# A change to a kernel

A Trainium2 kernel in raw Bass for eight cores. Each change is traced through the code before it is run; then its result is given, and at the end why.

## The inputs

From the reference program:

~~~python
D_MODEL = 1024
BATCH = 4
SEQ = 4096
DEPTH = 4
CHUNK = 64
N_A_LAYERS = DEPTH // 2
N_B_LAYERS = DEPTH - N_A_LAYERS
GMLP_BLOCK = 128
GMLP_WIDTH = D_MODEL
GMLP_GROUPS = 8
GMLP_GROUP_DIM = GMLP_WIDTH // GMLP_GROUPS
ATTN_HEADS = 16
HEAD_DIM = D_MODEL // ATTN_HEADS
LEFT_CHUNKS = 8
BAND_CHUNKS = LEFT_CHUNKS + 1
BAND = BAND_CHUNKS * CHUNK
REL_CLIP = 256
FFN_HIDDEN = 4 * D_MODEL
RMS_EPS = 1e-6
LN_EPS = 1e-5
NEG_INF = -1e30
def setup_inputs(seed: int = 0) -> dict:
    key = jax.random.key(seed)
    ks = jax.random.split(key, 16)
    nrm = jax.random.normal
    D, W, G, H = D_MODEL, GMLP_WIDTH, GMLP_GROUPS, ATTN_HEADS
    return {
        "x": nrm(ks[0], (BATCH, SEQ, D), jnp.float32),
        "norm_g": 1.0 + 0.1 * nrm(ks[1], (DEPTH, 4, D), jnp.float32),
        "a_w_in": nrm(ks[2], (N_A_LAYERS, D, 2 * W), jnp.float32) * D ** -0.5,
        "a_ln_g": 1.0 + 0.1 * nrm(ks[3], (N_A_LAYERS, W), jnp.float32),
        "a_ln_b": 0.02 * nrm(ks[4], (N_A_LAYERS, W), jnp.float32),
        "a_w_s": nrm(ks[5], (N_A_LAYERS, G, GMLP_BLOCK, GMLP_BLOCK), jnp.float32) * GMLP_BLOCK ** -0.5,
        "a_b_s": 1.0 + 0.1 * nrm(ks[6], (N_A_LAYERS, G, GMLP_BLOCK), jnp.float32),
        "a_w_out": nrm(ks[7], (N_A_LAYERS, W, D), jnp.float32) * W ** -0.5,
        "kv_norm_g": 1.0 + 0.1 * nrm(ks[8], (D,), jnp.float32),
        "w_k": nrm(ks[9], (D, D), jnp.float32) * D ** -0.5,
        "w_v": nrm(ks[10], (D, D), jnp.float32) * D ** -0.5,
        "b_w_q": nrm(ks[11], (N_B_LAYERS, D, D), jnp.float32) * D ** -0.5,
        "b_rel_bias": 0.5 * nrm(ks[12], (N_B_LAYERS, H, 2 * REL_CLIP + 1), jnp.float32),
        "b_w_o": nrm(ks[13], (N_B_LAYERS, D, D), jnp.float32) * D ** -0.5,
        "w_up": nrm(ks[14], (DEPTH, D, FFN_HIDDEN), jnp.float32) * D ** -0.5,
        "w_down": nrm(ks[15], (DEPTH, FFN_HIDDEN, D), jnp.float32) * FFN_HIDDEN ** -0.5,
    }
~~~

## The kernel

This version passes the check below. Parts that the changes do not touch are left out, as marked.

~~~python
from contextlib import ExitStack
import numpy as np
import concourse.bass as bass
import concourse.mybir as mybir
from concourse.bass_utils import run_bass_kernel_spmd
F32 = mybir.dt.float32
BF16 = mybir.dt.bfloat16
I32 = mybir.dt.int32
AF = mybir.ActivationFunctionType
ALU = mybir.AluOpType
FSLOTS = 3
MSLOTS = 2
RMS_EPS = 1e-6
LN_EPS = 1e-5
MASK = -1e30
HIGH = 3.0e38
TAIL = 2
SLOTS = [
    (None, [("load", 0), ("A", 0, 0)]),
    ((0, 0, 0), [("load", 1), ("A", 1, 0)]),
    ((1, 0, 0), [("A", 0, 1)]),
    ((0, 1, 0), [("A", 1, 1)]),
# ... lines 23 to 41 left out
TILES = [(0, 1, 2, 3), (0, 1), (2, 3)]
def mlp_steps(g, l, p):
    behind = []
    for j in range(32):
        if p:
            yield [("up", g, l, p, j, 0), ("up", g, l, p, j, 1)] + behind
            behind = [("upread", g, l, p, j)]
            continue
        for part in range(2):
            yield [("up", g, l, p, j, part)] + behind
            behind = [("upread", g, l, p, j)] if part else []
    for half in range(2):
        for s in range(4):
            for t in TILES[p]:
                for part in range(2):
                    yield [("down", g, l, p, half, s, t, part)] + behind
                    behind = [("downread", g, l, p, half, t)] if part and s == 3 else []
    yield behind
def prenorm_steps(norm):
    tiles = TILES[norm[3]]
    for t in tiles:
        yield 0.7, ("psq", norm, t)
    yield 0.5, ("pchain", norm, tiles[0], len(tiles))
    yield 0.9, ("phs", norm, tiles[0])
    for i, t in enumerate(tiles[1:]):
        yield (0.1 if i else 0.7), ("phs", norm, t)
        yield 0.6, ("ptr", norm, tiles[i])
    yield 0.7, ("ptr", norm, tiles[-1])
def postmlp_steps(g, l, p):
    yield 1.0, ("fchain", g, l, p)
    for t in TILES[p]:
        yield 0.7, ("fadd", g, l, p, t)
def join_steps(g, l, p, alone=False):
    norm = ("m", g, l, p)
    tiles = TILES[p]
    if alone:
        yield 0.0, ("gate", g, l, p, 0)
    for t in tiles:
        if alone:
            if t < 3:
                yield 0.0, ("gate", g, l, p, t + 1)
            yield 0.0, ("out", g, l, p, t)
        elif l < 2:
            yield (1.0 if t else 2.0), ("gate", g, l, p, t)
            yield 1.6, ("out", g, l, p, t)
        else:
            yield 1.0, ("out", g, l, p, t)
        yield 0.0, ("msq", g, l, p, t)
        yield 0.5, ("mmul", g, l, p, t)
        yield 0.0, ("mchain", g, l, p, t)
        yield 0.0, ("madd", g, l, p, t)
        if t > tiles[0]:
            yield 0.3, ("psq", norm, t - 1)
        if t == tiles[0] + 2:
            yield 0.3, ("pchain", norm, tiles[0], 2)
    if len(tiles) == 4:
        yield 0.3, ("phs", norm, 0)
        yield 0.3, ("phs", norm, 1)
    yield 0.7, ("psq", norm, tiles[-1])
    yield 0.7, ("pchain", norm, tiles[-2], 2)
    if len(tiles) == 4:
        yield 0.3, ("ptr", norm, 0)
    yield 0.3, ("phs", norm, tiles[-2])
    if len(tiles) == 4:
        yield 0.3, ("ptr", norm, 1)
    yield 0.3, ("phs", norm, tiles[-1])
    yield 0.5, ("ptr", norm, tiles[-2])
    yield 0.7, ("ptr", norm, tiles[-1])
def mixer_steps(parts, alone):
    for part in parts:
        kind, g = part[0], part[1]
        if kind == "store":
            yield from postmlp_steps(g, 3, part[2])
            for t in TILES[part[2]]:
# ... lines 116 to 123 left out
        if kind == "A":
# ... lines 125 to 130 left out
            for half in range(2):
                for t in range(4):
                    yield 0.8, ("v", g, l, half, t)
                    if half == 1:
                        yield 0.0, ("bn", g, l, t)
            yield 0.0, ("lnchain", g, l)
            for c in range(8):
                yield 1.0, ("u", g, l, c)
                if c % 2:
                    yield 0.0, ("lnid", g, l, c // 2)
            yield 0.0, ("bsrow", g, l)
            for t in range(4):
                yield 0.5, ("lnadd", g, l, t)
            yield from join_steps(g, l, 0, alone)
        if kind == "KV":
            yield from postmlp_steps(g, 1, 0)
            yield from prenorm_steps(("f", g, 1, 0))
            if g == 0:
                for t in range(4):
                    yield 0.0, ("x", 2, t)
            for c in range(8):
                yield 0.35, ("k", g, c)
            for half in range(2):
                for t in range(4):
                    yield 0.35, ("vv", g, half, t)
        if kind == "B":
            l, p = part[2:]
            tiles = TILES[p]
# ... lines 159 to 161 left out
            for h in range(2):
                yield 0.0, ("bias", g, l, p, h)
            if l == 3:
                yield from postmlp_steps(g, 2, p)
                yield from prenorm_steps(("f", g, 2, p))
            for c in range(8):
                yield 0.35, ("q", g, l, p, c)
            for n in range(items + 3):
                if n < items:
                    yield 0.0, ("S", g, l, p, n)
                    yield 0.0, ("sb", g, l, p, n)
                if n % nt == nt - 1 and n // nt + 2 < 16:
                    yield 0.0, ("bias", g, l, p, n // nt + 2)
                if 0 <= n - 2 < items:
                    yield 0.5, ("T", g, l, p, n - 2)
                if n < items:
                    yield (0.5 if n < 2 else 0.0), ("exp", g, l, p, n)
                if 0 <= n - 3:
                    yield 0.0, ("PV", g, l, p, n - 3)
                    if (n - 3) % 8 == 7:
                        yield 0.0, ("on", g, l, p, (n - 3) // 8)
            for t in tiles:
                yield (0.7 if t == tiles[0] else 0.3), ("oT", g, l, p, t)
            yield from join_steps(g, l, p)
def steps():
    for mlp, parts in SLOTS:
        left = list(mlp_steps(*mlp)) if mlp else []
        mixer = list(mixer_steps(parts, not mlp))
        total = sum(gap for gap, _ in mixer)
        most = 1.0 if any(part[0] == "B" for part in parts) else 1.25
        room = min(most, (len(left) - 2 * TAIL) / 2 / total) if total else 0.0
        if mlp:
            yield ("fgain",) + mlp
        at, done = 0.0, 0
        for gap, step in mixer:
            at += 2 * gap * room
            while done < min(int(at + 0.001), len(left)):
                yield from left[done]
                done += 1
            yield step
        for piece in left[done:]:
            yield from piece
def tcol(t):
    return slice(t * 128, (t + 1) * 128)
def columns(p):
    return slice(TILES[p][0] * 128, TILES[p][-1] * 128 + 128)
def item(p, n):
    return n // len(TILES[p]), TILES[p][n % len(TILES[p])]
def gains_of(norm):
    kind, g, l, p = norm
    if kind == "x":
        return 0, None
    if kind == "m":
        return (l * 4 + 2) * 8, None
    if l == 1:
        return 128, (64 if g >= 1 else None)
    return (l + 1) * 32, None
class Mark:
    def __init__(self, sem, table):
        self.sem, self.table, self.n = sem, table, 0
    def tick(self, *event):
        self.n += 1
        self.table[event] = self.n
        return self.sem, 1
    def at(self, *event):
        return self.sem, self.table.get(event, 1)
def build_program():
    tables = {}
    emit(bass.Bass("TRN2", target_bir_lowering=False, dynamic_dma_scratch_size=4096), tables)
    nc = bass.Bass("TRN2", target_bir_lowering=False, dynamic_dma_scratch_size=4096)
    emit(nc, tables)
    mybir.codegen_inst_isa_subclasses(nc)
    return nc
def emit(nc, tables):
    def dram(name, shape, kind="ExternalInput", dt=F32):
        return nc.dram_tensor(name, list(shape), dt, kind=kind).ap()
    x_d = dram("x", [2560, 1024])
    out_d = dram("out", [2048, 1024], kind="ExternalOutput")
    hm_d = dram("hm", [1, 512])
# ... lines 241 to 245 left out
    wsT_d = dram("wsT", [2, 128, 1024])
# ... lines 247 to 252 left out
    rb_d = dram("rb", [2, 16, 128, 640])
# ... lines 254 to 256 left out
    def sb(name, shape, dt):
        return nc.alloc_sbuf_tensor(name, list(shape), dt)
    hcur = [sb(f"hcur{i}", [128, 4, 1024], F32) for i in range(2)]
    KT = [sb(f"KT{i}", [128, 8, 512], BF16) for i in range(2)]
    VA = [sb(f"VA{i}", [128, 4, 1024], BF16) for i in range(2)]
# ... lines 262 to 269 left out
    L = sb("L", [128, 4160], F32)
# ... lines 271 to 278 left out
    stage = hidT[:, 0:16, :].rearrange("p j t -> p (j t)").bitcast(F32)
# ... lines 280 to 286 left out
    bsrow = L[:, 3072:3584].bitcast(BF16)
    sbias = [L[:, i * 640:(i + 1) * 640] for i in range(2)]
    bias = [L[:, 1280 + i * 640:1280 + (i + 1) * 640] for i in range(2)]
    P = [L[:, 2560 + i * 320:2560 + (i + 1) * 320].bitcast(BF16) for i in range(3)]
    PT = [L[:, 3520 + i * 320:3520 + (i + 1) * 320].bitcast(BF16) for i in range(2)]
    def raw0(lane, t):
        return hnT[lane][:, :, tcol(t)].bitcast(F32)
    def q_odd(g, l):
        return hnT[g % 2] if l == 2 else uT
    def vn(lane, t):
        return hnT[lane][:, 2 * t:2 * t + 2, :].rearrange("p c t -> p (c t)")
    PS = nc.alloc_psum_tensor("PS", [128, 4096], F32)
    def bank(b):
        return PS[:, b * 512:(b + 1) * 512]
    def bankT(b):
        return bank(b).bitcast(BF16).rearrange("p (c t) -> p c t", c=8)
# ... lines 303 to 309 left out
    def pre_cols(norm, t):
        if norm[0] == "m":
            return c_mid[t // 2], t % 2, 2, t // 2 * 2
        return c_pre, t, 4, TILES[norm[3]][0]
    fplan, mplan = [], []
    mlps, mixers, norms = [], [], []
    for step in steps():
# ... lines 317 to 333 left out
    def weights(kind, l, *s):
        if kind == "down":
            return wdn_d[l, 4 * s[0] + s[1]]
        w = {"up": wup_d, "in": win_d, "out": wout_d}[kind][l] if kind in ("up", "in", "out") else \
            {"q": wq_d, "o": wo_d}[kind][l - 2] if kind in ("q", "o") else {"k": wk_d, "v": wv_d}[kind]
        return w[s[0]]
    first = {("f", n): key not in fplan[:n] for n, key in enumerate(fplan)}
    first.update({("m", n): key not in mplan[:n] for n, key in enumerate(mplan)})
    f_kept, m_kept = list(dict.fromkeys(fplan)), list(dict.fromkeys(mplan))
    f_keep = nc.dram_tensor("f_keep", [len(f_kept), 128, 4096], BF16, kind="Internal").ap()
    m_keep = nc.dram_tensor("m_keep", [len(m_kept), 128, 4096], BF16, kind="Internal").ap()
    places = [slab[:, :, :] for slab in fslots + mslots]
    for i in range(2):
        places += [KT[i][:, :, :], VA[i][:, :, :].rearrange("p t (h c) -> p (t h) c", h=2)]
    ring = list(range(FSLOTS)) + list(range(FSLOTS + MSLOTS, len(places)))
    turns = [[] for _ in places]
    for n in range(6):
        turns[FSLOTS + n].append(("m", n))
    for n in range(len(fplan)):
        turns[ring[n % len(ring)] if n < 48 else n % FSLOTS].append(("f", n))
    for n in range(6, len(mplan)):
        turns[FSLOTS + n % MSLOTS].append(("m", n))
    place_of = {s: i for i, mine in enumerate(turns) for s in mine}
    after = {s: t for mine in turns for s, t in zip(mine, mine[1:])}
    def weights_of(s):
        return weights(*(fplan if s[0] == "f" else mplan)[s[1]])
    def kept(s):
        return f_keep[f_kept.index(fplan[s[1]])] if s[0] == "f" else m_keep[m_kept.index(mplan[s[1]])]
    def place(s):
        return places[place_of[s]]
    def flat(s):
        return place(s).rearrange("p a b -> p (a b)")
    def released(step):
        name, at = step[0], step[1:]
        return (name == "up" and at[3] % 4 == 3 and at[4] == 1) or (name == "down" and at[5:] == (TILES[at[2]][-1], 1)) or \
            (name in ("v", "vv") and at[-1] == 3) or (name in ("u", "k", "q") and at[-1] % 4 == 3) or \
            (name == "out" and at[3] == TILES[at[2]][-1])
    norm_before = dict(zip(norms[1:], norms))
# ... lines 372 to 376 left out
    mixer_before = dict(zip(mixers[1:], mixers))
    gmlps = [m[:2] for m in mixers if m[1] < 2]
    gmlp_before = dict(zip(gmlps[1:], gmlps))
    with ExitStack() as es:
        def sem(name):
            return es.enter_context(nc.semaphore(name))
        def mark(name):
            return Mark(sem(name), tables.setdefault(name, {}))
# ... lines 385 to 392 left out
        m_bias = [sem("bias0_in"), sem("bias1_in")]
        m_gT, m_id, m_hm = sem("gT_in"), sem("id_in"), sem("hm_in")
        m_ws = [sem("ws0_in"), sem("ws1_in")]
        p_up, p_down, p_tr = mark("pe_up"), mark("pe_down"), mark("pe_tr")
        p_v, p_u, p_gate, p_out = mark("pe_v"), mark("pe_u"), mark("pe_gate"), mark("pe_out")
# ... lines 398 to 403 left out
        a_k, a_vv, a_q = mark("act_k"), mark("act_vv"), mark("act_q")
        a_exp, a_oT = mark("act_exp"), mark("act_oT")
        d_set, d_self = mark("dve_set"), mark("dve_self")
        d_sqr, d_raw, d_rs, d_fadd, d_hn = mark("dve_sqr"), mark("dve_raw"), mark("dve_rs"), mark("dve_fadd"), mark("dve_hn")
        d_hq = mark("dve_hq")
        d_vn, d_gate, d_mul, d_madd = mark("dve_vn"), mark("dve_gate"), mark("dve_mul"), mark("dve_madd")
        d_sb, d_PT, d_on = mark("dve_sb"), mark("dve_PT"), mark("dve_on")
        block = es.enter_context(nc.Block())
        def arrived(s):
            i = place_of[s]
            mine = turns[i][:turns[i].index(s) + 1]
            casts = sum(first[t] for t in mine)
            return (m_cast[i], 16 * casts) if first[s] else (m_back[i], 16 * (len(mine) - casts))
        def stored(s):
            i = place_of[s]
            return m_stored[i], 16 * sum(first[t] for t in turns[i][:turns[i].index(s) + 1])
        def last_product(step):
            name, at = step[0], step[1:]
            mark = {"up": p_up, "down": p_down, "v": p_v, "vv": p_vv, "u": p_u, "k": p_k, "q": p_q, "out": p_out}[name]
            return mark.at(*(at[:4] if name == "up" else at[:6] if name == "down" else at))
        @block.sync
        def _(sp):
            used = {"f": 0, "m": 0}
            done = {"f": 0, "m": 0}
            def keep(kind):
                s = kind, used[kind]
                used[kind] += 1
                if first[s]:
                    sp.wait_ge(*arrived(s))
                    sp.dma_start(out=kept(s), in_=flat(s)).then_inc(m_stored[place_of[s]], 16)
            def load(kind, step):
                s = kind, done[kind]
                done[kind] += 1
                if s in after and not first[after[s]]:
                    sp.wait_ge(*last_product(step))
                    if first[s]:
                        sp.wait_ge(*stored(s))
                    sp.dma_start(out=flat(after[s]), in_=kept(after[s])).then_inc(m_back[place_of[s]], 16)
            out_done = {}
            for step in steps():
# ... lines 444 to 449 left out
                    keep("f")
                if (name in ("v", "vv") and at[-1] == 0) or (name in ("k", "u", "q") and at[-1] % 4 == 0):
                    keep("m")
                if name == "out" and at[3] == TILES[at[2]][0]:
                    keep("m")
                    keep("m")
                if name == "v" and step[1:] == (0, 0, 0, 0):
                    sp.dma_start(out=stage[0:1, 2176:2688], in_=hm_d[:, :]).then_inc(m_hm, 16)
                    for l in range(2):
                        sp.dma_start(out=stage[:, l * 1024:(l + 1) * 1024], in_=wsT_d[l]).then_inc(m_ws[l], 16)
                if name == "x":
                    g, t = step[1:]
                    lane = g % 2
                    if g == 2:
                        sp.wait_ge(*a_hs.at(("f", 0, 1, 0), t))
                    if g > 2:
                        sp.wait_ge(m_out[lane][t], 16 * out_done[lane])
                    sp.dma_start(out=hcur[lane][:, t, :], in_=x_d[g * 512 + t * 128:g * 512 + (t + 1) * 128, :]).then_inc(m_x[lane][t], 16)
                    if g == 0 and t == 0:
                        sp.dma_start(out=stage[:, 2048:2176], in_=id_d[:, :]).then_inc(m_id, 16)
                        sp.dma_start(out=gT[:, :], in_=gT_d[:, :]).then_inc(m_gT, 16)
                if name == "store":
                    g, p, t = step[1:]
                    lane = g % 2
                    out_done[lane] = (g + 1) // 2 if lane else g // 2
                    sp.wait_ge(*d_fadd.at(g, 3, p, t))
                    sp.dma_start(out=out_d[(g - 1) * 512 + t * 128:(g - 1) * 512 + (t + 1) * 128, :], in_=hcur[lane][:, t, :]).then_inc(m_out[lane][t], 16)
                if name == "fgain":
                    g, l, p = step[1:]
                    if (g, l, p) in mlp_before:
                        before = mlp_before[g, l, p]
                        sp.wait_ge(*d_raw.at(*before, 1, TILES[before[2]][-1]))
                    sp.dma_start(out=gb[1][:, :], in_=ng_d[l * 4 + 3:l * 4 + 4, :].partition_broadcast(128)).then_inc(m_gb[1], 16)
                if name == "mgain":
                    g, l, p = step[1:]
                    if (g, l, p) == mixers[0]:
                        for t in range(4):
                            sp.wait_ge(m_x[0][t], 16)
                    if (g, l, p) in mixer_before:
                        before = mixer_before[g, l, p]
                        sp.wait_ge(*d_mul.at(*before, TILES[before[2]][-1]))
                    sp.dma_start(out=gb[0][:, :], in_=ng_d[l * 4 + 1:l * 4 + 2, :].partition_broadcast(128)).then_inc(m_gb[0], 16)
                if name == "lngain":
                    g, l = step[1:]
                    if (g, l, 0) in mixer_before:
                        sp.wait_ge(*p_out.at(*mixer_before[g, l, 0], 3))
                    sp.dma_start(out=lnt[0], in_=lng_d[l:l + 1, :].partition_broadcast(128)).then_inc(m_ln[0], 16)
                    sp.dma_start(out=lnt[1], in_=lnb_d[l:l + 1, :].partition_broadcast(128)).then_inc(m_ln[1], 16)
                    sp.dma_start(out=bstage, in_=bs_d[l:l + 1, :].partition_broadcast(128)).then_inc(m_bs, 16)
                if name == "bias":
                    g, l, p, h = step[1:]
                    nt = len(TILES[p])
                    if h < 2:
                        before = mixer_before[g, l, p]
                        sp.wait_ge(*p_out.at(*before, TILES[before[2]][-1]))
                    else:
                        sp.wait_ge(*d_sb.at(g, l, p, nt * (h - 2) + nt - 1))
                    sp.dma_start(out=bias[h % 2], in_=rb_d[l - 2, h]).then_inc(m_bias[h % 2], 16)
            for lane in range(2):
                for t in range(4):
                    sp.wait_ge(m_out[lane][t], 16 * out_done[lane])
        @block.gpsimd
        def _(pool):
            done = {"f": 0, "m": 0}
            def cast(s):
                pool.dma_start(out=flat(s), in_=weights_of(s)).then_inc(m_cast[place_of[s]], 16)
            def load(kind, step):
                s = kind, done[kind]
                done[kind] += 1
                if s in after and first[after[s]]:
                    pool.wait_ge(*last_product(step))
                    if first[s]:
                        pool.wait_ge(*stored(s))
                    cast(after[s])
            cast(("m", 0))
            cast(("m", 1))
            for t in range(4):
                pool.wait_ge(m_x[0][t], 16)
            for n in range(2, 6):
                cast(("m", n))
            for n in range(FSLOTS):
                cast(("f", n))
            for step in steps():
                name = step[0]
                if released(step):
                    load("f" if name in ("up", "down") else "m", step)
                    if name == "out":
                        load("m", step)
        @block.tensor
        def _(pe):
            f = m = 0
            held = {}
            def take_f():
                nonlocal f
                pe.wait_ge(*arrived(("f", f)))
                f += 1
                return place(("f", f - 1))
            def take_m():
                nonlocal m
                pe.wait_ge(*arrived(("m", m)))
                m += 1
                return place(("m", m - 1))
            def mm8(out, lhs, rhs):
                for kc in range(8):
                    i = pe.matmul(out, lhsT=lhs(kc), rhs=rhs(kc), start=(kc == 0), stop=(kc == 7))
                return i
            pe.wait_ge(*a_set.at("ident"))
            pe.wait_ge(*d_set.at("start"))
            for step in steps():
                name, at = step[0], step[1:]
                if name == "up":
                    g, l, p, j, part = at
                    cols = columns(p)
                    if part == 0:
# ... lines 564 to 569 left out
                        elif (g, l, p) in mlp_before:
                            before = mlp_before[g, l, p]
                            pe.wait_ge(*(d_raw.at(*before, 1, j) if j in TILES[before[2]] else a_relu.at(*before, 28 + j)))
                    for kc in range(4 * part, 4 * part + 4):
                        i = pe.matmul(bank(j % 4)[:, cols], lhsT=wf[:, kc, tcol(j % 4)], rhs=hnT[g % 2][:, kc, cols], start=(kc == 0), stop=(kc == 7))
# ... lines 575 to 588 left out
                        i = pe.matmul(bank(t), lhsT=hidT[:, 8 * s + kk, tcol(t)], rhs=wf[:, kk, :],
                                      start=(s == 0 and kk == 0), stop=(s == 3 and kk == 7))
                    if part:
                        i.then_inc(*p_down.tick(g, l, p, half, s, t))
                if name == "ptr":
                    norm, t = at
                    b = 4 + (t % 2 if norm[0] == "m" else t)
                    pe.wait_ge(*a_hs.at(norm, t))
                    if norm[0] == "m":
                        if t - 2 in TILES[norm[3]]:
                            pe.wait_ge(*d_hn.at(norm, t - 2))
                    elif norm in norm_before:
                        if norm_before[norm][0] == "m":
                            pe.wait_ge(*d_hn.at(norm_before[norm], TILES[norm_before[norm][3]][-1]))
                        else:
                            pe.wait_ge(*a_vv.at(0, 1, t))
                    for c in range(8):
                        i = pe.transpose(out=bankT(b)[:, c, :], in_=hs[t][:, tcol(c)], identity=ident[:, :])
                    i.then_inc(*p_tr.tick(*at))
                if name == "v":
# ... lines 609 to 611 left out
                    if half == 0:
                        pe.wait_ge(*d_hn.at(("f", g, 0, 0) if l else ("x", g, 0, 0), t))
                    else:
                        pe.wait_ge(*a_v.at(g, l, 0, t))
# ... lines 616 to 674 left out
                if name == "q":
# ... lines 676 to 679 left out
                    if c > 3:
                        pe.wait_ge(*a_q.at(g, l, p, c - 4))
                    elif l == 2 and p == 2:
                        pe.wait_ge(*d_hn.at(("m", g, l, 1), 1))
                        pe.wait_ge(*d_mul.at(g, l, 1, 1))
                    elif l == 2:
                        pe.wait_ge(*a_vv.at(g, 1, c))
                    else:
                        pe.wait_ge(*d_hn.at(("f", g, 2, p), TILES[p][-1]))
                    mm8(bank(4 + c % 4)[:, columns(p)], lambda kc: w[:, kc, tcol(c % 4)], lambda kc: src[:, kc, columns(p)]).then_inc(*p_q.tick(*at))
                if name == "S":
                    g, l, p, n = at
                    h, ti = item(p, n)
                    q = (q_odd(g, l) if h % 2 else qT)[:, h // 2, tcol(ti)]
                    before, here = KT[(g - 1) % 2][:, h // 2, :], KT[g % 2][:, h // 2, :]
                    old = (4 - ti) * 128
                    if n == 0:
                        pe.wait_ge(*a_q.at(g, l, p, 7))
                        pe.wait_ge(*a_set.at("hm"))
                    else:
                        pe.wait_ge(*d_sb.at(g, l, p, n - 1))
                    if g == 1:
                        pe.matmul(scores[:, 0:old], lhsT=ones_row[:, :], rhs=hmrow[:, 0:old], start=True, stop=False)
                    pe.matmul(scores[:, 0:old], lhsT=q, rhs=before[:, ti * 128:512], start=(g > 1), stop=True)
# ... lines 704 to 735 left out
        def _(act):
# ... lines 737 to 739 left out
            for step in steps():
# ... lines 741 to 804 left out
                if name == "msq":
                    g, l, p, t = at
                    act.wait_ge(*p_out.at(*at))
                    act.activation(out=hs[t][:, :], in_=pair67, func=AF.Square, accum_out=c_join[t][:, 0:1]).then_inc(*a_msq.tick(*at))
                if name == "k":
                    g, c = at
                    act.wait_ge(*p_k.at(*at))
                    if c == 0 and g < 2:
                        act.wait_ge(*stored(turns[FSLOTS + MSLOTS + 2 * g][-1]))
                    act.activation(out=KT[g % 2][:, c, :], in_=bank(4 + c % 4), func=AF.Copy).then_inc(*a_k.tick(*at))
                if name == "vv":
                    g, half, t = at
                    act.wait_ge(*p_vv.at(*at))
                    if (half, t) == (0, 0) and g < 2:
                        act.wait_ge(*stored(turns[FSLOTS + MSLOTS + 2 * g + 1][-1]))
                    act.activation(out=VA[g % 2][:, t, half * 512:(half + 1) * 512], in_=bank(4 + t), func=AF.Copy).then_inc(*a_vv.tick(*at))
                if name == "q":
                    g, l, p, c = at
                    act.wait_ge(*p_q.at(*at))
                    act.activation(out=qT[:, c, columns(p)], in_=bank(4 + c % 4)[:, columns(p)], func=AF.Copy, scale=c_q[0])
                    act.activation(out=q_odd(g, l)[:, c, columns(p)], in_=bank(4 + c % 4)[:, columns(p)], func=AF.Copy, scale=c_q[1]).then_inc(*a_q.tick(*at))
                if name == "exp":
                    g, l, p, n = at
                    act.wait_ge(*d_sb.at(*at))
                    if n > 2:
                        act.wait_ge(*p_T.at(g, l, p, n - 3))
                    act.activation(out=P[n % 3], in_=sbias[n % 2], func=AF.Exp, scale=-1.0, bias=c_max[:, n % 4:n % 4 + 1],
                                   accum_out=c_sum[:, n % 16:n % 16 + 1]).then_inc(*a_exp.tick(*at))
                if name == "oT":
                    g, l, p, t = at
                    act.wait_ge(*p_oT.at(*at))
                    act.activation(out=uT[:, :, tcol(t)], in_=bankT(4 + t % 2), func=AF.Copy).then_inc(*a_oT.tick(*at))
        @block.vector
        def _(dve):
            def step_of(instr):
                instr.then_inc(*d_self.tick(d_self.n))
                dve.wait_ge(d_self.sem, d_self.n)
            def rsqrt(x, scale, eps, out, c, *event):
                n = out.shape[-1]
                a, y, p, q = [c[:, i * n:(i + 1) * n] for i in range(4)]
                step_of(dve.tensor_scalar(out=a, in0=x, scalar1=scale, scalar2=eps, op0=ALU.mult, op1=ALU.add))
                step_of(dve.tensor_scalar(out=y.bitcast(I32), in0=a.bitcast(I32), scalar1=-0.5, scalar2=1597463007.0,
                                          op0=ALU.mult, op1=ALU.add))
                step_of(dve.tensor_tensor(out=p, in0=y, in1=y, op=ALU.mult))
                step_of(dve.scalar_tensor_tensor(out=q, in0=p, scalar=-0.5, in1=a, op0=ALU.mult, op1=ALU.mult))
                step_of(dve.scalar_tensor_tensor(out=y, in0=q, scalar=1.5, in1=y, op0=ALU.add, op1=ALU.mult))
                step_of(dve.tensor_tensor(out=p, in0=y, in1=y, op=ALU.mult))
                step_of(dve.scalar_tensor_tensor(out=q, in0=p, scalar=-0.5, in1=a, op0=ALU.mult, op1=ALU.mult))
                dve.scalar_tensor_tensor(out=out, in0=q, scalar=1.5, in1=y, op0=ALU.add, op1=ALU.mult).then_inc(*d_rs.tick(*event))
                dve.wait_ge(*d_rs.at(*event))
# ... lines 855 to 858 left out
            dve.memset(stat[0:64, 200:201], 0.125)
            dve.memset(stat[64:128, 201:202], 0.125).then_inc(*d_set.tick("start"))
            dve.wait_ge(m_gT, 16)
            biases = 0
            for step in steps():
# ... lines 864 to 868 left out
                if name == "downread":
                    g, l, p, half, t = at
                    if t == TILES[p][0] and half == 0:
                        dve.wait_ge(m_gb[1], 16 * (mlps.index((g, l, p)) + 1))
                    dve.wait_ge(*a_fsq.at(*at))
                    if half == 0:
# ... lines 875 to 892 left out
                    norm, t, n = at
                    c, i, places, first = pre_cols(norm, t)
                    dve.wait_ge(*a_psq.at(norm, t + n - 1))
                    rsqrt(c[:, i:i + n], 1.0 / 1024, RMS_EPS, c[:, places + i:places + i + n], c[:, 4 * places:8 * places], norm, first)
                if name == "ptr":
                    norm, t = at
                    b = 4 + (t % 2 if norm[0] == "m" else t)
                    gain, _ = gains_of(norm)
                    dve.wait_ge(*p_tr.at(*at))
                    i = dve.tensor_tensor(out=hnT[norm[1] % 2][:, :, tcol(t)], in0=bankT(b),
                                          in1=gT[:, gain:gain + 8].unsqueeze(2).to_broadcast([128, 8, 128]), op=ALU.mult)
                    i.then_inc(*d_hn.tick(*at))
                if name == "k" and at[1] == 0 and gains_of(("f", at[0], 1, 0))[1] is not None:
                    extra = gains_of(("f", at[0], 1, 0))[1]
                    for t in range(4):
                        dve.tensor_tensor(out=uT[:, :, tcol(t)], in0=bankT(4 + t),
                                          in1=gT[:, extra:extra + 8].unsqueeze(2).to_broadcast([128, 8, 128]), op=ALU.mult).then_inc(*d_hq.tick(at[0], t))
                if name == "bn":
                    g, l, t = at
                    dve.wait_ge(*a_v.at(g, l, 1, t))
                    dve.bn_stats(out=lnstat[t][:, 0:6], in_=vF[:, t, 0:512])
                    step_of(dve.bn_stats(out=lnstat[t][:, 6:12], in_=vF[:, t, 512:1024]))
                    step_of(dve.bn_aggr(out=c_ln[:, 2 * t:2 * t + 2], in_=lnstat[t][:, 0:12]))
                if name == "lnchain":
                    if at == gmlps[0]:
                        for i in range(2):
                            dve.wait_ge(m_ws[i], 16)
                            dve.memset(stage[:, i * 1024:(i + 1) * 1024].rearrange("p (g i) -> p g i", g=8)[64:128, :, 0:64],
                                       0.0).then_inc(*d_set.tick("mask", i))
                    mv = c_ln[:, 0:8].rearrange("p (t two) -> p t two", two=2)
                    rsqrt(mv[:, :, 1], 1.0, LN_EPS, c_ln[:, 8:12], c_ln[:, 16:32], "ln var", *at)
                    dve.scalar_tensor_tensor(out=c_ln[:, 12:16], in0=mv[:, :, 0], scalar=-1.0, in1=c_ln[:, 8:12],
                                             op0=ALU.mult, op1=ALU.mult).then_inc(*d_rs.tick("ln", *at))
                if name == "lnid":
                    g, l, t = at
                    if t == 0:
                        dve.wait_ge(m_ln[0], 16 * (gmlps.index((g, l)) + 1))
                    dve.wait_ge(*a_ln.at(*at))
                    step_of(dve.tensor_tensor(out=vF[:, t, :], in0=vF[:, t, :], in1=lnt[0], op=ALU.mult))
                if name == "lnadd":
                    g, l, t = at
                    if t == 0:
                        dve.wait_ge(m_ln[1], 16 * (gmlps.index((g, l)) + 1))
                        dve.wait_ge(*p_u.at(g, l, 7))
                    dve.tensor_tensor(out=vn(g % 2, t), in0=vF[:, t, :], in1=lnt[1], op=ALU.add).then_inc(*d_vn.tick(*at))
# ... lines 938 to 944 left out
                if name == "mmul":
                    g, l, p, t = at
                    if t == TILES[p][0]:
                        dve.wait_ge(m_gb[0], 16 * (mixers.index((g, l, p)) + 1))
                    if t - 2 in TILES[p]:
                        dve.wait_ge(*d_madd.at(g, l, p, t - 2))
# ... lines 951 to 996 left out
    def panels(w):
        w = f(w)
        n, k, c = w.shape
        return f(w.reshape(n, k // 128, 128, c // 512, 512).transpose(0, 3, 2, 1, 4).reshape(n, c // 512, 128, k * 4))
# ... lines 1001 to 1028 left out
_PROGRAM = []
def run(inputs, trace=False):
    if not _PROGRAM:
        _PROGRAM.append(build_program())
    in_maps = prep_inputs(**inputs)
    res = run_bass_kernel_spmd(_PROGRAM[0], in_maps, core_ids=list(range(8)), trace=trace)
    out = np.empty((4, 4096, 1024), np.float32)
    for c in range(8):
        b, half = c // 2, c % 2
        out[b, half * 2048:(half + 1) * 2048] = res.results[c]["out"]
    return out, res
def kernel(**inputs):
    out, _ = run(inputs)
    return out
~~~

## The check

Each version is built for the chip and then run in the instruction-level simulator with its race detector on. The run must end, and the outputs must be finite and agree with the reference within bounds. A version can fail by a data race, a semaphore race, a deadlock, NaN or inf, wrong values, a read of memory that it has not written, or a refusal by the build. The simulator fills memory that was never written with NaN and refuses most reads of bytes that still belong to an earlier tile.

## Change 1, to the kernel above

~~~diff
--- before.py
+++ after.py
@@ -65,7 +65,7 @@
     yield 0.9, ("phs", norm, tiles[0])
     for i, t in enumerate(tiles[1:]):
         yield (0.1 if i else 0.7), ("phs", norm, t)
-        yield 0.6, ("ptr", norm, tiles[i])
+        yield (0.6 if i else 1.2), ("ptr", norm, tiles[i])
     yield 0.7, ("ptr", norm, tiles[-1])
 def postmlp_steps(g, l, p):
     yield 1.0, ("fchain", g, l, p)
@@ -97,16 +97,20 @@
     if len(tiles) == 4:
         yield 0.3, ("phs", norm, 0)
         yield 0.3, ("phs", norm, 1)
-    yield 0.7, ("psq", norm, tiles[-1])
-    yield 0.7, ("pchain", norm, tiles[-2], 2)
+    yield (0.7 if len(tiles) == 4 else 1.2), ("psq", norm, tiles[-1])
+    yield (0.7 if len(tiles) == 4 else 1.2), ("pchain", norm, tiles[-2], 2)
     if len(tiles) == 4:
         yield 0.3, ("ptr", norm, 0)
-    yield 0.3, ("phs", norm, tiles[-2])
-    if len(tiles) == 4:
+        yield 0.3, ("phs", norm, 2)
         yield 0.3, ("ptr", norm, 1)
-    yield 0.3, ("phs", norm, tiles[-1])
-    yield 0.5, ("ptr", norm, tiles[-2])
-    yield 0.7, ("ptr", norm, tiles[-1])
+        yield 0.3, ("phs", norm, 3)
+        yield 0.8, ("ptr", norm, 2)
+        yield 0.7, ("ptr", norm, 3)
+    else:
+        yield 0.8, ("phs", norm, tiles[0])
+        yield 0.8, ("phs", norm, tiles[1])
+        yield 1.2, ("ptr", norm, tiles[0])
+        yield 1.2, ("ptr", norm, tiles[1])
 def mixer_steps(parts, alone):
     for part in parts:
         kind, g = part[0], part[1]
@@ -134,11 +138,11 @@
                     if half == 1:
                         yield 0.0, ("bn", g, l, t)
             yield 0.0, ("lnchain", g, l)
+            yield 0.0, ("bsrow", g, l)
             for c in range(8):
                 yield 1.0, ("u", g, l, c)
                 if c % 2:
                     yield 0.0, ("lnid", g, l, c // 2)
-            yield 0.0, ("bsrow", g, l)
             for t in range(4):
                 yield 0.5, ("lnadd", g, l, t)
             yield from join_steps(g, l, 0, alone)
@@ -149,7 +153,7 @@
                 for t in range(4):
                     yield 0.0, ("x", 2, t)
             for c in range(8):
-                yield 0.35, ("k", g, c)
+                yield (0.35 if c else 1.8), ("k", g, c)
             for half in range(2):
                 for t in range(4):
                     yield 0.35, ("vv", g, half, t)
@@ -165,7 +169,7 @@
                 yield from postmlp_steps(g, 2, p)
                 yield from prenorm_steps(("f", g, 2, p))
             for c in range(8):
-                yield 0.35, ("q", g, l, p, c)
+                yield (1.2 if c == 0 and l == 3 else 0.35), ("q", g, l, p, c)
             for n in range(items + 3):
                 if n < items:
                     yield 0.0, ("S", g, l, p, n)
@@ -173,7 +177,7 @@
                 if n % nt == nt - 1 and n // nt + 2 < 16:
                     yield 0.0, ("bias", g, l, p, n // nt + 2)
                 if 0 <= n - 2 < items:
-                    yield 0.5, ("T", g, l, p, n - 2)
+                    yield (0.4 if p else 0.6), ("T", g, l, p, n - 2)
                 if n < items:
                     yield (0.5 if n < 2 else 0.0), ("exp", g, l, p, n)
                 if 0 <= n - 3:
@@ -181,7 +185,7 @@
                     if (n - 3) % 8 == 7:
                         yield 0.0, ("on", g, l, p, (n - 3) // 8)
             for t in tiles:
-                yield (0.7 if t == tiles[0] else 0.3), ("oT", g, l, p, t)
+                yield (1.2 if t == tiles[0] else 0.3), ("oT", g, l, p, t)
             yield from join_steps(g, l, p)
 def steps():
     for mlp, parts in SLOTS:
@@ -345,14 +349,13 @@
     places = [slab[:, :, :] for slab in fslots + mslots]
     for i in range(2):
         places += [KT[i][:, :, :], VA[i][:, :, :].rearrange("p t (h c) -> p (t h) c", h=2)]
-    ring = list(range(FSLOTS)) + list(range(FSLOTS + MSLOTS, len(places)))
+    f_early, m_early = [0, 1, 2, 5, 6], [3, 4, 7, 8]
+    f_shared, m_shared = 48, mplan.index(("v", None, 1), 28)
     turns = [[] for _ in places]
-    for n in range(6):
-        turns[FSLOTS + n].append(("m", n))
     for n in range(len(fplan)):
-        turns[ring[n % len(ring)] if n < 48 else n % FSLOTS].append(("f", n))
-    for n in range(6, len(mplan)):
-        turns[FSLOTS + n % MSLOTS].append(("m", n))
+        turns[f_early[n % 5] if n < f_shared else n % 3].append(("f", n))
+    for n in range(len(mplan)):
+        turns[m_early[n % 4] if n < m_shared else 3 + n % 2].append(("m", n))
     place_of = {s: i for i, mine in enumerate(turns) for s in mine}
     after = {s: t for mine in turns for s, t in zip(mine, mine[1:])}
     def weights_of(s):
@@ -453,10 +456,6 @@
                 if name == "out" and at[3] == TILES[at[2]][0]:
                     keep("m")
                     keep("m")
-                if name == "v" and step[1:] == (0, 0, 0, 0):
-                    sp.dma_start(out=stage[0:1, 2176:2688], in_=hm_d[:, :]).then_inc(m_hm, 16)
-                    for l in range(2):
-                        sp.dma_start(out=stage[:, l * 1024:(l + 1) * 1024], in_=wsT_d[l]).then_inc(m_ws[l], 16)
                 if name == "x":
                     g, t = step[1:]
                     lane = g % 2
@@ -468,6 +467,10 @@
                     if g == 0 and t == 0:
                         sp.dma_start(out=stage[:, 2048:2176], in_=id_d[:, :]).then_inc(m_id, 16)
                         sp.dma_start(out=gT[:, :], in_=gT_d[:, :]).then_inc(m_gT, 16)
+                    if g == 0 and t == 3:
+                        sp.dma_start(out=stage[0:1, 2176:2688], in_=hm_d[:, :]).then_inc(m_hm, 16)
+                        for l in range(2):
+                            sp.dma_start(out=stage[:, l * 1024:(l + 1) * 1024], in_=wsT_d[l]).then_inc(m_ws[l], 16)
                 if name == "store":
                     g, p, t = step[1:]
                     lane = g % 2
@@ -496,15 +499,6 @@
                     sp.dma_start(out=lnt[0], in_=lng_d[l:l + 1, :].partition_broadcast(128)).then_inc(m_ln[0], 16)
                     sp.dma_start(out=lnt[1], in_=lnb_d[l:l + 1, :].partition_broadcast(128)).then_inc(m_ln[1], 16)
                     sp.dma_start(out=bstage, in_=bs_d[l:l + 1, :].partition_broadcast(128)).then_inc(m_bs, 16)
-                if name == "bias":
-                    g, l, p, h = step[1:]
-                    nt = len(TILES[p])
-                    if h < 2:
-                        before = mixer_before[g, l, p]
-                        sp.wait_ge(*p_out.at(*before, TILES[before[2]][-1]))
-                    else:
-                        sp.wait_ge(*d_sb.at(g, l, p, nt * (h - 2) + nt - 1))
-                    sp.dma_start(out=bias[h % 2], in_=rb_d[l - 2, h]).then_inc(m_bias[h % 2], 16)
             for lane in range(2):
                 for t in range(4):
                     sp.wait_ge(m_out[lane][t], 16 * out_done[lane])
@@ -521,13 +515,11 @@
                     if first[s]:
                         pool.wait_ge(*stored(s))
                     cast(after[s])
-            cast(("m", 0))
-            cast(("m", 1))
             for t in range(4):
                 pool.wait_ge(m_x[0][t], 16)
-            for n in range(2, 6):
+            for n in range(4):
                 cast(("m", n))
-            for n in range(FSLOTS):
+            for n in range(5):
                 cast(("f", n))
             for step in steps():
                 name = step[0]
@@ -592,12 +584,9 @@
                         i.then_inc(*p_down.tick(g, l, p, half, s, t))
                 if name == "ptr":
                     norm, t = at
-                    b = 4 + (t % 2 if norm[0] == "m" else t)
+                    b = 4 + t
                     pe.wait_ge(*a_hs.at(norm, t))
-                    if norm[0] == "m":
-                        if t - 2 in TILES[norm[3]]:
-                            pe.wait_ge(*d_hn.at(norm, t - 2))
-                    elif norm in norm_before:
+                    if norm[0] != "m" and norm in norm_before:
                         if norm_before[norm][0] == "m":
                             pe.wait_ge(*d_hn.at(norm_before[norm], TILES[norm_before[norm][3]][-1]))
                         else:
@@ -694,7 +683,7 @@
                     before, here = KT[(g - 1) % 2][:, h // 2, :], KT[g % 2][:, h // 2, :]
                     old = (4 - ti) * 128
                     if n == 0:
-                        pe.wait_ge(*a_q.at(g, l, p, 7))
+                        pe.wait_ge(*a_q.at(g, l, p, 5))
                         pe.wait_ge(*a_set.at("hm"))
                     else:
                         pe.wait_ge(*d_sb.at(g, l, p, n - 1))
@@ -830,6 +819,15 @@
                         act.wait_ge(*p_T.at(g, l, p, n - 3))
                     act.activation(out=P[n % 3], in_=sbias[n % 2], func=AF.Exp, scale=-1.0, bias=c_max[:, n % 4:n % 4 + 1],
                                    accum_out=c_sum[:, n % 16:n % 16 + 1]).then_inc(*a_exp.tick(*at))
+                if name == "bias":
+                    g, l, p, h = step[1:]
+                    nt = len(TILES[p])
+                    if h < 2:
+                        before = mixer_before[g, l, p]
+                        act.wait_ge(*p_out.at(*before, TILES[before[2]][-1]))
+                    else:
+                        act.wait_ge(*d_sb.at(g, l, p, nt * (h - 2) + nt - 1))
+                    act.dma_start(out=bias[h % 2], in_=rb_d[l - 2, h]).then_inc(m_bias[h % 2], 16)
                 if name == "oT":
                     g, l, p, t = at
                     act.wait_ge(*p_oT.at(*at))
@@ -896,7 +894,7 @@
                     rsqrt(c[:, i:i + n], 1.0 / 1024, RMS_EPS, c[:, places + i:places + i + n], c[:, 4 * places:8 * places], norm, first)
                 if name == "ptr":
                     norm, t = at
-                    b = 4 + (t % 2 if norm[0] == "m" else t)
+                    b = 4 + t
                     gain, _ = gains_of(norm)
                     dve.wait_ge(*p_tr.at(*at))
                     i = dve.tensor_tensor(out=hnT[norm[1] % 2][:, :, tcol(t)], in0=bankT(b),
@@ -909,16 +907,16 @@
                                           in1=gT[:, extra:extra + 8].unsqueeze(2).to_broadcast([128, 8, 128]), op=ALU.mult).then_inc(*d_hq.tick(at[0], t))
                 if name == "bn":
                     g, l, t = at
+                    if (g, l, t) == (0, 0, 0):
+                        for i in range(2):
+                            dve.wait_ge(m_ws[i], 16)
+                            dve.memset(stage[:, i * 1024:(i + 1) * 1024].rearrange("p (g i) -> p g i", g=8)[64:128, :, 0:64],
+                                       0.0).then_inc(*d_set.tick("mask", i))
                     dve.wait_ge(*a_v.at(g, l, 1, t))
                     dve.bn_stats(out=lnstat[t][:, 0:6], in_=vF[:, t, 0:512])
                     step_of(dve.bn_stats(out=lnstat[t][:, 6:12], in_=vF[:, t, 512:1024]))
                     step_of(dve.bn_aggr(out=c_ln[:, 2 * t:2 * t + 2], in_=lnstat[t][:, 0:12]))
                 if name == "lnchain":
-                    if at == gmlps[0]:
-                        for i in range(2):
-                            dve.wait_ge(m_ws[i], 16)
-                            dve.memset(stage[:, i * 1024:(i + 1) * 1024].rearrange("p (g i) -> p g i", g=8)[64:128, :, 0:64],
-                                       0.0).then_inc(*d_set.tick("mask", i))
                     mv = c_ln[:, 0:8].rearrange("p (t two) -> p t two", two=2)
                     rsqrt(mv[:, :, 1], 1.0, LN_EPS, c_ln[:, 8:12], c_ln[:, 16:32], "ln var", *at)
                     dve.scalar_tensor_tensor(out=c_ln[:, 12:16], in0=mv[:, :, 0], scalar=-1.0, in1=c_ln[:, 8:12],
~~~

### Trace

1. Hunks in order.
   - Step gaps in `prenorm_steps`, `join_steps`, KV, B: only the interleave moves. The two-tile and four-tile branches are split.
   - `bsrow` moves ahead of `u`.
   - Slab places: f uses 0,1,2,5,6 below 48; m uses 3,4,7,8 below `m_shared`, then 3,4.
   - The hm/ws loads move to the `x` step (0,3).
   - `bias` loads move from the SP queue to the ACT queue.
   - Opening casts on Pool: four m, five f, all after the x loads.
   - `ptr` of an "m" norm uses bank 4+t; its wait on `d_hn` t-2 goes.
   - `S` at n=0 waits `a_q` 5, not 7.
   - The mask memsets move to `bn` (0,0,0).

2. Join order. For four tiles the old sequence was phs 2, ptr 1, phs 3, ptr 2, ptr 3, and the new branch yields the same. For two tiles it was phs, phs, ptr, ptr, also kept. Only gaps differ.

3. `ptr` banks. Can ptr 2 or 3 of an m norm write bank 6 or 7 while `pair67` is still read? The reader of tile 3 is `mmul` on DVE and `msq` on ACT. `ptr` waits `a_hs.at(norm, t)`; the scaling follows pchain(2,2), which waits `a_psq` of tile 3. The squares need the sum written by `madd` 3, which follows `mmul` 3. `msq` 3 is earlier on ACT, a strict FIFO by the Trainium skill. The parts of this chain in left-out lines cannot be quoted, but the printed ends agree. Each of four tiles now has its own bank, so the removed t-2 wait has nothing to guard. The next f norm waits `d_hn` of the last tile of the m norm before it, and `q` for l=2, p=2 follows p=1, whose tiles 0 and 1 still use banks 4 and 5.

4. `S` at n=0 with `a_q` 5. Head 0 reads chunk 0. Chunks 6 and 7 are needed from h=12, at n=48 for four tiles or n=24 for two. By then PE has run T for early items, which must follow exp, and exp follows `q` 7 on ACT. Banks: c=6 and 7 use 6 and 7, so the change fits `scores` lying in banks 4 and 5; that definition is left out. No fault shows in the printed lines.

5. `bias` on ACT. The trip at n=3, p=0 issues h=2 and waits `d_sb` at 4*0+3=3. S 3 and sb 3 are yielded before it, and sb 3 needs only head 0's bias, issued at the part's start. sb 3 needs `sbias` freed by exp 1, earlier on ACT. No cycle forms. The m_bias increments come from one queue, each after the reader of the earlier load, so no count mixes. HWDGE from ACT is allowed by the Trainium skill.

6. hm/ws loads and mask. `stage` is hidT, columns 0:2688 of 4096, and at x (0,3) only the identity's columns, 2048:2176, have been used, which the hm/ws loads do not touch. The memsets still wait `m_ws`, 16 each, and run earlier in the DVE queue than before. Any wait on the ("mask", i) events is met sooner. `bsrow` earlier: its input comes by `m_bs`, whose load waits for `p_out` of the mixer before, so old readers of L[3072:3584] are done. The instruction itself is left out.

7. f places. Layer 0 of two lanes and layer 1 of lane 0 give 3*16=48 slabs. Place 5 gets n%5==3, last 43; place 6 gets 44. Both are read by PE before KV 0, both are first loads (layer 1), so `stored(turns[5][-1])` and `stored(turns[6][-1])` cover them. n=48, 49, 50 follow 45, 46, 47 in places 0, 1, 2. Closed.

8. m places. Places: 3 and 4 are mslots, 5=KT0, 6=VA0, 7=KT1, 8=VA1. Question: does every m slab in 7 and 8 end its use before KV 1 writes KT1 and VA1? Slab counts, from `released` and `keep`: A takes 2 v + 2 u + 2 out = 6; KV takes k0, k1, v0, v1 = 4; B takes 2 q + 2 out = 4. The printed slots put A(0,0), A(1,0), A(0,1), A(1,1) first: n=0..23. KV 0 follows the MLP of (0,1,0) and itself loads x 2, so lane 0 has no earlier third A: n=24..27, v1 at 27. The `index(..., 28)` search therefore finds KV 1's v1.

9. With a A-parts and b B-parts between KV 0 and KV 1, k0 of KV 1 is 28+6a+4b, v0 is 30+6a+4b, and `m_shared` is 31+6a+4b. All of k0, k1, v0 lie below `m_shared`, so they use `m_early[n % 4]`. SLOTS beyond the printed lines is not visible, so both parities are tried.
   - a even: k0→3, k1→4, v0 has n%4=2 → place 7, which is KT1.
   - a odd: k0 has n%4=2 → place 7, KT1; k1→8; v0→3.

10. Case a even, say a=0. v0 is n=30, not first, so SP loads it into KT1 once `p_vv` of n=26's last step is met (`p_vv` (0,0,3)), incrementing `m_back[7]`. ACT at `k` (1,0) waits `p_k` (1,0) and `stored(turns[7][-1])`, then writes `KT[1][:, 0, :]`. `stored` counts only the stores of first loads, not the load of n=30. PE waits `arrived` for 30 only at vv. So DMA and ACT write the same bytes, and vv would read keys as weights if ACT came second.

11. Case a odd. k0's slab is KT1 itself. PE `k` (1,0) ends, ACT writes `KT[1][:, 0, :]`, which is the slab's kc=0 row, while PE's `k` (1,1) reads `w[:, 0, 128:256]`. PE need not wait on ACT's write for c=1, since the first four products use separate banks. That is unordered.

12. Could the ACT `stored` wait close it? It holds for stores to DRAM of cast slabs, and the printed `k` branch has no wait on `m_back` or on the slab's last product. The old version had only n<6 in the m prefix and f<48 in 5 to 8, so nothing lived there at KV 1. The overlap is new.

13. Weighing: the moves of bias, masks, banks and `S` show no fault in the printed lines. The slab table puts one of KV 1's own weight slabs in KT1 for either parity. The first symptom expected is two unordered accesses to KT1 (DMA or PE against ACT). Wrong values would come second. The residual doubt is the unseen plan order. A data race is the forecast.

Verdict before the run: it fails with a data race (chance of passing: 9 in 100).

### Result

The version failed with a data race.

~~~text
RaceCondition: Single-core race (core 0)
WRITE(KT1) without proper synchronization with prior op READ(KT1) which is PE instruction #3821, but this WRITE is only synchronized with PE instructions through #3816.
Prior Instruction I-5751 :  PE Matmult out=[dt.float32@PS_set+2560:[[4096, 128], [1, 512]]] in=[dt.bfloat16@hnT1_set:[[4096, 128], [1, 512]], dt.bfloat16@KT1_set+128:[[4096, 128], [1, 128]]] start_tensor_calc=True stop_tensor_calc=False tile_size=(128, 128) tile_position=(0, 0) 
Current Instruction I-28586 : ACT Activation out=[dt.bfloat16@KT1_set:[[4096, 128], [1, 512]]] in=[dt.float32@PS_set+2048:[[4096, 128], [1, 512]], 0, 1, 0] func=ActivationFunctionType.Copy  update:S[act_k]++1
~~~

## Trying a fix

Step 11 found this fault. The message's WRITE is ACT's `k` (1,0) from `PS+2048` into KT1; its READ, PE #3821 at KT1+128, is `k` (1,1), kc=0, writing `PS+2560`. `m_shared` must stop at KV 1's k0, the first slab needed there.

~~~diff
--- before.py
+++ after.py
@@ -351,5 +351,5 @@
         places += [KT[i][:, :, :], VA[i][:, :, :].rearrange("p t (h c) -> p (t h) c", h=2)]
     f_early, m_early = [0, 1, 2, 5, 6], [3, 4, 7, 8]
-    f_shared, m_shared = 48, mplan.index(("v", None, 1), 28)
+    f_shared, m_shared = 48, mplan.index(("k", None, 0), 28)
     turns = [[] for _ in places]
     for n in range(len(fplan)):
~~~

KV 1's four slabs now use places 3 and 4. With one A part between, k0 is n=34 and follows 32 in place 3; k1 follows 33 in place 4. The last slabs in KT1 and VA1 are 30 and 31, read by PE before `k` (1,0). The cut for f at 48 already holds. The key form for k and the plan order are likely, not printed, and a later fault could have been hidden. Chance of passing: 86 in 100.

The patched version passed the check.

The pass confirms that KV 1's weights may not lie in KT1 as ACT fills it; the patched version was not run on a chip. It cures the fault with no added wait. It gives up the two early places of k0 and k1, which now wait for places 3 and 4. The key form and slab numbers rested on left-out lines. The other hunks passed only together. For the order that ran, a wait in ACT's `k` branch before its first write, on `p_k` (1,3), the last product that reads k0, would be another place (not run). A wait there on the last k product, `p_k` (1,7), would not do: product 4 writes bank 4 again and so has to follow ACT's read of product 0, which closes a cycle.

## Why change 1 failed

The rule comes from the message: a write must be ordered after each earlier read of the same bytes. `stored(...)` orders a store to DRAM, and `p_k` (1,0) covers one product, not the later ones that read the same slab. Before the change only m slabs below 6 and f slabs below 48 lay in places 5 to 8, finished by then. A chip could be harmed (not run): engines synchronize only through semaphores by the Trainium skill, so PE may read keys as weights.

The trace in hindsight. Step 11 decided it, and its odd case is the one that ran. The message settles the parity left open in step 9. Step 10's even case was not run; the patched version removes it too, since k0 onwards leave KT1.

Step 11's claim that PE need not wait for c=1 rested on left-out `k` lines, and the message supports it. Steps 3, 4 and 6 leaned on left-out lines; the patched version keeps those edits, and its pass found no fault in them together.

To carry over. When weight slabs are lent space in a tensor that a later step fills, find the last slab placed there and check that its final PE read, not just its store to DRAM, comes before the first write by a wait; if the stage that fills the tensor also reads weights from it, its first write over them must wait for their last read, and that read must not itself depend on the write.
